# A change to a kernel

A Trainium2 kernel in raw Bass. Each change is traced through the code before it is run; then its result is given, and at the end why.

## The inputs

From the reference program:

~~~python
D_MODEL = 2048
BATCH = 1
SEQ = 256
DEPTH = 2
DEC_BATCH = 8
DEC_SEQ = 8
PAST_LEN = 2048
PAGE_SIZE = 128
BRANCH = D_MODEL // 2
N_BRANCH = 3
A_HEADS = 16
A_KV_HEADS = 4
A_HEAD_DIM = BRANCH // A_HEADS
A_GROUP = A_HEADS // A_KV_HEADS
WINDOW = 128
ROPE_THETA = 10000.0
POOL_WINDOWS = (2, 4, 8, 16)
POOL_GROUPS = 4
POOL_GROUP_DIM = BRANCH // POOL_GROUPS
POOL_HIST = 15
C_HEADS = 4
C_KEY = BRANCH // 2
C_DK = C_KEY // C_HEADS
C_DV = BRANCH // C_HEADS
C_GATE_RANK = 16
C_GATE_TAU = 16.0
GLA_CHUNK = 64
EPS = 1e-6
SPLITS = (BRANCH, A_KV_HEADS * A_HEAD_DIM, A_KV_HEADS * A_HEAD_DIM, BRANCH,
          BRANCH, BRANCH,
          C_KEY, C_KEY, BRANCH, C_GATE_RANK, BRANCH,
          N_BRANCH * D_MODEL)
IN_COLS = sum(SPLITS)
kernel_name = 'hybrid_swa_pool_gla_gated_step'
_drawn_inputs = setup_inputs
def setup_inputs(seed: int = 0) -> dict:
    key = jax.random.key(seed)
    ks = jax.random.split(key, 20)
    f32 = jnp.float32
    nrm = lambda k, shape: jax.random.normal(k, shape, dtype=f32)
    return {
        'x_prompt': nrm(ks[0], (BATCH, SEQ, D_MODEL)),
        'x_sample': nrm(ks[1], (DEC_BATCH, DEC_SEQ, D_MODEL)),
        'cache_a_k': nrm(ks[2], (DEPTH, DEC_BATCH, WINDOW, A_KV_HEADS, A_HEAD_DIM)),
        'cache_a_v': nrm(ks[3], (DEPTH, DEC_BATCH, WINDOW, A_KV_HEADS, A_HEAD_DIM)),
        'state_pool': nrm(ks[4], (DEPTH, DEC_BATCH, POOL_HIST, BRANCH)),
        'state_gla': nrm(ks[5], (DEPTH, DEC_BATCH, C_HEADS, C_DK, C_DV)),
        'norm_g': 1.0 + 0.02 * nrm(ks[6], (DEPTH, D_MODEL)),
        'w_in': nrm(ks[7], (DEPTH, D_MODEL, IN_COLS)) * D_MODEL ** -0.5,
        'q_norm_g': 1.0 + 0.02 * nrm(ks[8], (DEPTH, A_HEAD_DIM)),
        'k_norm_g': 1.0 + 0.02 * nrm(ks[9], (DEPTH, A_HEAD_DIM)),
        'sinks': nrm(ks[10], (DEPTH, A_HEADS)),
        'w_pool': nrm(ks[11], (DEPTH, POOL_GROUPS, POOL_GROUP_DIM, POOL_GROUP_DIM)) * POOL_GROUP_DIM ** -0.5,
        'pool_scale': 1.0 + 0.02 * nrm(ks[12], (DEPTH, BRANCH)),
        'w_gate_lr': nrm(ks[13], (DEPTH, C_GATE_RANK, C_KEY)) * C_GATE_RANK ** -0.5,
        'b_gate': 0.1 * nrm(ks[14], (DEPTH, C_KEY)),
        'gla_norm_g': 1.0 + 0.02 * nrm(ks[15], (DEPTH, C_DV)),
        'w_branch': nrm(ks[16], (DEPTH, N_BRANCH, BRANCH, D_MODEL)) * BRANCH ** -0.5,
        'w_out': nrm(ks[17], (DEPTH, D_MODEL, D_MODEL)) * D_MODEL ** -0.5,
    }
def setup_inputs(seed=0):
    import zlib
    import numpy as np
    out = dict(_drawn_inputs(seed))
    spreads = {}
    factors = {'q_norm_g': 58.575, 'sinks': 32.271, 'pool_scale': 7.561, 'gla_norm_g': 6.427}
    for name, (base, spread) in spreads.items():
        noise = np.random.default_rng([zlib.crc32(name.encode()), seed]).standard_normal(out[name].shape)
        drawn = base * np.exp(spread * noise) if base else spread * noise
        out[name] = __import__('jax').numpy.asarray(drawn.astype(out[name].dtype))
    for name, factor in factors.items():
        out[name] = (out[name] * factor).astype(out[name].dtype)
    return out
~~~

## The kernel

This version passes the check below. Parts that the changes do not touch are left out, as marked.

~~~python
from contextlib import ExitStack
import concourse.bass as bass
from concourse import mybir
F32 = mybir.dt.float32
F32R = mybir.dt.float32r
BF16 = mybir.dt.bfloat16
U8 = mybir.dt.uint8
ALU = mybir.AluOpType
ACT = mybir.ActivationFunctionType
AX = mybir.AxisListType
P = 128
DEPTH = 2
D = 2048
BRANCH = 1024
SEQ = 256
NB = 8
TS = 8
SMP = NB * TS
TOK = SEQ + SMP
KT_D = D // P
WINDOW = 128
HEADS = 16
KVH = 4
HD = 64
GH = 4
DK = 128
DV = 256
RANK = 16
# ... lines 29 to 31 left out
LEVELS = [1, 2, 4, 8, 16, 32, 64]
G_CQ, G_CK, G_CV, G_U, G_BZ, G_K, G_V, G_Q, G_CZ, G_AZ = 0, 2, 4, 8, 12, 16, 17, 18, 22, 26
# ... lines 34 to 36 left out
PAIRS = D // 256
# ... lines 38 to 41 left out
BR_A, BR_B, BR_C = 0, 1, 2
# ... lines 43 to 49 left out
LR_GROUP = LR_AT // 4
C_COS, C_SIN, C_IDENT, C_BLOCK, C_KEEP, C_INVC, C_BSEL, C_END = 0, 320, 640, 768, 896, 1216, 1280, 1288
R_NG, R_QG, R_KG, R_SINK, R_SSINK, R_PS, R_BG, R_GG, R_END = 0, 16, 17, 18, 34, 35, 43, 47, 49
def side_steps():
# ... lines 54 to 66 stand in the diff
    put(45, "second_chunk", 0, (0, 1, 2, 3))
    for k in range(8):
        put(53 + 2 * k, "sample_gla", k, (0, 1, 3))
    for k in range(2):
        put(69 + 2 * k, "gla_norm", k, (0, 1))
    put(72, "k_norm", 0, (2, 3))
    put(75, "kv_turn", 0, (2, 3))
# ... lines 74 to 88 stand in the diff
BANKS = {(n, k): banks for b in STEPS for n, k, banks in STEPS[b]}
# ... lines 90 to 100 stand in the diff
    return per_layer * l + k // STATES + 1
def slot_banks(j):
    return BANKS[("scores", j)]
def trunk(nc, ins, outs):
    with ExitStack() as ctx:
# ... lines 106 to 138 left out
        ones = place("ones", [P, P])
# ... lines 140 to 142 left out
        ta = place("ta", [P, 2, TOK])
# ... lines 144 to 156 left out
        o_c = place("o_c", [P, 8, TOK], at=mix0)
# ... lines 158 to 160 left out
        lev_e = place("lev_e", [P, GH, TOK], at=mix0 + 24 * T1)
        lev_k = place("lev_k", [P, GH, TOK], at=mix0 + 28 * T1)
# ... lines 163 to 174 left out
        squares = place("squares", [P, 4, TOK], at=part_c)
        w_gate = place("w_gate", [P, GH * DK], at=part_c + 12288 + 6144)
        cq = place("cq", [P, GH, TOK], at=part_a)
        ck = place("ck", [P, GH, TOK], at=part_a + 4 * T1)
# ... lines 179 to 185 left out
        side = ctx.enter_context(nc.psum_tensor("side", [P, 4, 512], F32))
# ... lines 187 to 192 left out
        step_done = sem("step_done")
        vec_done = sem("vec_done")
        act_done = sem("act_done")
        act_given = sem("act_given")
        gate_sigmoid = sem("gate_sigmoid")
        gated_hi = sem("gated_hi")
        exps_done = sem("exps_done")
        level_exp = sem("level_exp")
        level_k = sem("level_k")
# ... lines 202 to 233 left out
            def mark(self, *key):
                marks[key] = (self.s, self.value())
        def col(l, c, lo=0, hi=P):
            return par[lo:hi, l, c:c + 1]
        def two(t):
            return t.unsqueeze(1).to_broadcast([t.shape[0], 2, t.shape[1]])
# ... lines 240 to 248 left out
            return 2 * (BEATS * l + beat + 1)
        def segs(t3, B):
            n = TOK if B <= 4 else SEQ
            return t3[:, :, 0:n].rearrange("p h (a b) -> p h a b", b=2 * B), n // (2 * B)
# ... lines 253 to 258 stand in the diff
            v = Counted(dve, vec_done)
            given = [0]
            def from_act():
                given[0] += 1
                dve.wait_ge(act_given, loop_given[0] + given[0])
            loop_given = [0]
            free = [0]
            def split_lo(Q, s0):
                for s in range(2):
                    i = (2 * s0 + s) % 4
                    dve.wait_ge(hi_ready, Q * 2 + (s + 1))
                    dve.tensor_tensor(w_lo[i][:, :], raw[s0 % 4][:, 512 * s:512 * s + 512],
                                      w_hi[i][:, :].bitcast(F32), ALU.subtract).then_inc(lo_ready, 1)
# ... lines 272 to 304 left out
            def take(l, g):
                G = GROUPS * l + group_no(g)
                end = last_half(l, first_beat(g) + 3)
                r2 = two(rstd[:, :])
                if g < G_CK:
                    read_group(l, G, end, lambda ps: dve.scalar_tensor_tensor(
                        cq[:, 2 * g:2 * g + 2, :], ps, float(DK) ** -0.5, r2, ALU.mult, ALU.mult))
                elif g < G_CV:
                    i = 2 * (g - G_CK)
                    read_group(l, G, end, lambda ps: dve.tensor_tensor(ck[:, i:i + 2, :], ps, r2, ALU.mult))
                elif g < G_U:
                    i = 2 * (g - G_CV)
                    read_group(l, G, end, lambda ps: dve.tensor_tensor(o_c[:, i:i + 2, :], ps, r2, ALU.mult))
                elif g < G_BZ:
                    pool_pair(l, g - G_U, G, end)
                elif g in (G_K, G_V) or G_Q <= g < G_CZ:
                    dst = ta if g != G_V else tb
                    if g == G_Q:
                        dve.wait_ge(kv_out, 48 * l + 48)
                    read_group(l, G, end, lambda ps: dve.tensor_tensor(dst[:, :, :], ps, r2, ALU.mult))
                else:
                    gate_pair(l, g, G, end)
                marks[("taken", l, g)] = (main_free, G + 1)
                if g < G_U or G_K <= g < G_CZ:
                    settle_group(G)
            pool_src = [None]
            def pool_pair(l, gi, G, end):
# ... lines 332 to 337 left out
                for t in range(2):
# ... lines 339 to 341 left out
                    last = dve.tensor_tensor(out, ps[:, t, SEQ:TOK].rearrange("p (b t) -> p b t", t=TS),
# ... lines 343 to 345 left out
                last.then_inc(main_free, 1)
# ... lines 347 to 377 left out
            def gate_product(l, g):
                n, o, i = gated_parts(g)
                if g == G_AZ:
                    from_act()
                dve.wait_ge(gate_sigmoid, len(GATED) * l + GATED.index(g) + 1)
                tt(ta[:, :, :], ta[:, :, :], tc[:, :, :], ALU.mult)
                tt(ta[:, :, :], ta[:, :, :], o[:, i:i + 2, :], ALU.mult)
                v.mark("gated", l, g)
            def gate_low(l, g):
                n, o, i = gated_parts(g)
                dve.wait_ge(gated_hi, len(GATED) * l + GATED.index(g) + 1)
                v(dve.tensor_tensor(br_lo[n][:, i:i + 2, :], ta[:, :, :], br_hi[n][:, i:i + 2, :].bitcast(F32),
                                    ALU.subtract))
                v.settle()
                v.mark("branch", l, g)
            def log_decay(l):
                wait_step(l, "gate", 0)
# ... lines 395 to 398 left out
            def log_decay_sum(l):
# ... lines 400 to 402 left out
                stt(lev_q[:, :, :], lev_e[:, :, :], -1.0 / 16.0, lev_q[:, :, :], ALU.mult, ALU.add)
                for h in range(GH):
                    v(dve.tensor_tensor_scan(cb[:, h, :], keep, lev_q[:, h, :], 0.0, ALU.mult, ALU.add))
# ... lines 406 to 409 left out
                v.mark("decay", l, 0)
            def level_prep(l, k):
                B = LEVELS[k - 1]
                e4, n = segs(lev_e, B)
# ... lines 414 to 422 stand in the diff
                w = segs(lev_e, B)[1] * 2 * B
                dve.wait_ge(level_exp, 7 * l + k)
                v(dve.tensor_tensor(odd_blocks(lev_q, B, 0, w), odd_blocks(cq, B, 0, w), odd_blocks(lev_e, B, 0, w), ALU.mult))
                v.mark("level", l, k)
            def level_take(l, k):
                wait_step(l, "level", k)
                B = LEVELS[k - 1] if k else 0
                for c in range(3 if k <= 3 else 2):
                    rows, n = (P, P) if c < 2 else (SMP, SMP)
                    att = (att_p[:, c, :] if c < 2 else att_s[0:SMP, :]).rearrange("p (h t) -> p h t", h=GH)
                    mask = gmask[0:rows, k:k + 1, 0:n]
                    got = side[0:rows, c, 0:GH * (n // 2 if k else n)].rearrange("p (h t) -> p h t", h=GH)
                    if k:
                        att, mask = odd_blocks(att, B), odd_blocks(mask, B)
                        got = got.rearrange("p h (a b) -> p h a b", b=B)
                    mask = mask.to_broadcast([rows, GH] + list(att.shape[2:]))
# ... lines 439 to 443 left out
            def carry_prep(l):
                wait_step(l, "level", 7)
                dve.wait_ge(level_k, 7 * l + 7)
# ... lines 447 to 500 left out
            def rope_end(l, name, k):
# ... lines 502 to 505 left out
                if name == "q_norm":
                    for t in range(2):
                        for i in range(2):
                            rows = slice(HD * i, HD * i + HD)
# ... lines 510 to 513 left out
            def prompt_softmax(l, j):
                p, small = probs[j % 2], smalls[j % 2]
                b0, b1 = slot_banks(j)
                wait_step(l, "scores", j)
                p2 = p[:, :].rearrange("p (h k) -> p h k", h=2)
                late = p2[:, :, 0:256]
                early = p2[:, :, 256:384]
# ... lines 521 to 537 left out
            def prompt_probs(l, j):
                p, small = probs[j % 2], smalls[j % 2]
                p2 = p[:, :].rearrange("p (h k) -> p h k", h=2)
                late, early = p2[:, :, 0:256], p2[:, :, 256:384]
# ... lines 542 to 550 left out
            def sample_softmax(l, k):
                p, small = probs[k % 2], smalls[k % 2]
                b0, = BANKS[("sample_scores", k)]
                wait_step(l, "sample_scores", k)
# ... lines 555 to 581 left out
            def vector_part(l, beat):
# ... lines 583 to 593 left out
                if beat == 3:
                    from_act()
                if beat == LR_AT + 1:
# ... lines 597 to 599 left out
                    dve.tensor_tensor(ta[:, 0, :], group_psum(GROUPS * l + LR_GROUP)[:, 0, :], rstd[:, :],
                                      ALU.mult).then_inc(main_free, 1)
                    marks[("lr", l, 0)] = (main_free, GROUPS * l + LR_GROUP + 1)
                if beat == 12:
                    log_decay_sum(l)
                for g in gated_at(beat, 2):
# ... lines 606 to 616 stand in the diff
                for k in range(8):
                    if k and beat == 18 + 2 * k:
                        level_scale(l, k)
# ... lines 620 to 626 stand in the diff
                for name, k, _ in STEPS.get(beat, ()):
                    if name == "gate":
                        log_decay(l)
                    elif name == "level":
# ... lines 631 to 643 left out
                        gla_scale(l, k)
                    elif name in ("k_norm", "q_norm"):
                        rope_pair(l, name, k)
                    elif name == "scores":
# ... lines 648 to 653 stand in the diff
                if beat == 34:
                    carry_prep(l)
# ... lines 656 to 661 stand in the diff
                b = 0
                for jj in range(2):
                    for n in range(3):
                        for part in range(6):
                            split_lo(i * 36 + (Q0 + b + 2), Q0 + b + 2)
                            b += 1
                            if part == 3:
                                dve.wait_ge(half_used, i * 72 + 2 * (Q0 + b))
                                dve.tensor_tensor(ta[:, :, :], group_psum(G0), two(rstd[:, :]),
                                                  ALU.mult).then_inc(main_free, 1)
                        dve.wait_ge(half_used, i * 72 + 2 * (Q0 + b))
                        from_act()
                        dst = tc if n == 0 else ta
# ... lines 675 to 686 left out
            def out_body(l, i, py, last_layer):
                Q0 = BEATS * l + IN_BEATS + MIX_BEATS
                G0 = GROUPS * l + 1 + N_IN + 6 * PAIRS
                for jj in range(2):
# ... lines 691 to 697 left out
                    dve.tensor_tensor(y[:, :, :], y[:, :, :], group_psum(G0 + jj), ALU.add).then_inc(main_free, 1)
# ... lines 699 to 756 left out
        def _(act):
            a = Counted(act, act_done)
            def give(instruction):
                instruction.then_inc(act_given, 1)
                given[0] += 1
            given = [0]
            table = [None]
# ... lines 764 to 768 left out
            def split_hi(Q, s0):
                act.wait_ge(raw_in[s0 % 4], (Q - s0) * 4 + (16 * (s0 // 4) + 16))
                for s in range(2):
# ... lines 772 to 774 left out
                    act.activation(w_hi[i][:, :], raw[s0 % 4][:, 512 * s:512 * s + 512], ACT.Copy).then_inc(hi_ready, 1)
            def wait_step(l, name, k):
                act.wait_ge(step_done, N_STEPS * l + STEP_NO[(name, k)] + 1)
            def vec(*key):
                wait_mark(act, *key)
            act.dma_start(par[:, :, :], ins["params"]).then_inc(params_in, 16)
            for j in range(8):
                act.dma_start(x_first[:, 2 * j:2 * j + 2, :], ins["x_pairs"][j]).then_inc(x_in[j], 16)
# ... lines 783 to 798 left out
            def ext_fill(l, gi):
# ... lines 800 to 804 left out
                for t in range(2):
                    a(act.activation(ext[:, t, 0:HIST], hist[:, 2 * gi + t, 0:HIST], ACT.Copy))
                    last = act.activation(
                        ext[:, t, HIST + SEQ:EXT].rearrange("p (b t) -> p b t", t=HIST + TS)[:, :, 0:HIST],
                        hist[:, 2 * gi + t, HIST:].rearrange("p (b t) -> p b t", t=HIST), ACT.Copy)
                    if t == 0:
                        a(last)
                give(last)
            def hist_take(l, gi):
                vec("ext_full", l, gi)
                act.wait_ge(act_given, given[0])
                for t in range(2):
                    a(act.activation(hist[:, 2 * gi + t, 0:HIST], ext[:, t, SEQ:SEQ + HIST], ACT.Copy))
                    a(act.activation(
                        hist[:, 2 * gi + t, HIST:].rearrange("p (b t) -> p b t", t=HIST),
                        ext[:, t, HIST + SEQ:EXT].rearrange("p (b t) -> p b t", t=HIST + TS)[:, :, TS:], ACT.Copy))
                a.mark("hist", l, gi)
            def gate_high(l, g):
                n, g0 = (BR_B, G_BZ) if g < G_K else (BR_C, G_CZ) if g < G_AZ else (BR_A, G_AZ)
# ... lines 824 to 829 stand in the diff
                        first_x(j)
                if beat == 3:
                    act.wait_ge(rms_done, l + 1)
                    marks[("rms_taken", l, 0)] = inverse_root(rstd[:, :], rms_psum, 1.0 / D)
                if beat in (35, 38, 42, 46):
# ... lines 835 to 852 stand in the diff
                        vec("gate_in", l, 0)
                        a(act.activation(lev_e[:, :, :], lev_q[:, :, :], ACT.Abs))
                        a.settle()
                        a(act.activation(lev_e[:, :, :], lev_e[:, :, :], ACT.Exp, scale=-1.0))
                        a.settle()
                        act.activation(lev_e[:, :, :], lev_e[:, :, :], ACT.Ln, bias=1.0).then_inc(softplus_done, 1)
                    elif name == "v_turn_prompt":
                        wait_step(l, name, k)
                        a(act.activation(v_gla[:, 0:2, 256 * k:256 * k + 256],
                                         side[:, 3, :].rearrange("p (c n) -> p c n", c=2), ACT.Copy))
                        a.mark(name, l, k)
                    elif name == "v_turn_sample":
                        wait_step(l, name, k)
                        a(act.activation(v_gla[0:SMP, 2, 256 * k:256 * k + 256], side[0:SMP, 3, 0:256], ACT.Copy))
                        a.mark(name, l, k)
                    elif name == "k_turn":
# ... lines 869 to 895 left out
                    elif name in ("k_norm", "q_norm"):
# ... lines 897 to 901 left out
                        for q in range(4):
                            ins = act.activation(tc[32 * q:32 * q + 32, :, :], ta[32 * (q ^ 1):32 * (q ^ 1) + 32, :, :],
                                                 ACT.Copy)
                            if q == 3:
                                ins.then_inc(swapped, 1)
                            else:
                                a(ins)
                    elif name == "kv_turn":
# ... lines 910 to 912 left out
                        a(act.activation(v_tok[0:SMP, 2, :], side[0:SMP, 3, 0:256], ACT.Copy))
                        a.mark(name, l, k)
                    elif name == "scores":
                        p, small = probs[k % 2], smalls[k % 2]
                        use_ln_exp()
                        vec("masked", l, k)
                        for i in range(4):
                            lo, n = ((0, 256), (384, 256), (256, 128), (640, 128))[i]
                            a(act.activation(p[:, lo:lo + n], p[:, lo:lo + n], ACT.Exp, bias=small[:, 4 + i:5 + i],
                                             accum_out=small[:, 12 + i:13 + i]))
                        act.activation(small[:, 20:24], small[:, 8:12], ACT.Exp).then_inc(exps_done, 1)
                    elif name == "p_turn":
                        wait_step(l, name, k)
                        a(act.activation(probs[k % 2][:, :].rearrange("p (h k) -> p h k", h=2),
                                         side[:, banks[0]:banks[0] + 2, 0:384], ACT.Copy))
                        a.mark(name, l, k)
# ... lines 929 to 935 stand in the diff
                        use_ln_exp()
                        vec("sample_masked", l, k)
                        for i in range(2):
                            a(act.activation(p[:, 192 * i:192 * i + 192], p[:, 192 * i:192 * i + 192], ACT.Exp,
                                             bias=small[:, 4 + i:5 + i], accum_out=small[:, 12 + i:13 + i]))
                        act.activation(small[:, 20:22], small[:, 8:10], ACT.Exp).then_inc(exps_done, 1)
                    elif name == "sample_p_turn":
                        wait_step(l, name, k)
                        s3 = side[:, banks[0], :].rearrange("p (b n) -> p b n", b=4)
                        p3 = probs[k % 2][:, 0:512].rearrange("p (b n) -> p b n", b=4)
                        a(act.activation(p3[:, 0:2, :], s3[:, 0:2, :], ACT.Copy))
                        a(act.activation(p3[0:SMP, 2:4, :], s3[0:SMP, 2:4, :], ACT.Copy))
                        a.mark(name, l, k)
                    elif name == "sample_pv" and k == 3:
                        wait_step(l, name, k)
# ... lines 951 to 968 stand in the diff
                    a(act.activation(edge[:, :, 0:2], cb[:, :, 0:SEQ].rearrange("p h (a b) -> p h a b", b=P)[:, :, :, P - 1],
                                     ACT.Exp))
                    a(act.activation(edge[:, :, 2:], cb[:, :, SEQ:TOK].rearrange("p h (a b) -> p h a b", b=TS)[:, :, :, TS - 1],
                                     ACT.Exp))
                    give(act.activation(lev_e[:, :, :], cb[:, :, :], ACT.Exp))
                    vec("end_gap", l, 0)
                    give(act.activation(lev_e[:, :, :], lev_e[:, :, :], ACT.Exp))
                for k in range(2):
# ... lines 977 to 984 stand in the diff
                        act.wait_ge(s, n)
                        if name == "q_norm":
                            vec("roped", l, ("q_norm", k - 1) if k else ("k_norm", 0))
                        a(act.activation(tc[:, :, :], ta[:, :, :], ACT.Square))
                        a.mark("head_squares", l, (name, k))
            def mix_body(l, i):
# ... lines 991 to 993 left out
                for jj in range(2):
                    for n in range(3):
                        for part in range(6):
                            split_hi(i * 36 + (Q0 + b + 2), Q0 + b + 2)
                            b += 1
                            if part == 3:
                                act.wait_ge(main_free, i * 12 + (G0 + 6 * jj + 2 * n + 1))
                                act.activation(tb[:, :, :], ta[:, :, :], ACT.Sigmoid).then_inc(act_given, 1)
# ... lines 1002 to 1026 left out
        def _(sp):
            def load(Q, s0):
                if s0 >= 4:
                    sp.wait_ge(lo_ready, Q * 2 - 6)
                sp.dma_start(raw[s0 % 4][:, :], ins["w_stream"][bass.ds(Q, 1)].rearrange("a p n -> (a p) n")
                             if not isinstance(Q, int) else ins["w_stream"][Q]).then_inc(raw_in[s0 % 4], 16)
# ... lines 1033 to 1041 left out
        def _(pool):
            def load(dst, src, s):
                pool.dma_start(dst, src).then_inc(s, 16)
            def store_y(l, j):
                pool.wait_ge(main_free, GROUPS * l + 1 + N_IN + 6 * PAIRS + j + 1)
                load((outs["y"] if l == DEPTH - 1 else ins["y_mid"])[j], (ta, tb)[j % 2][:, :, :], y_out[j % 2])
            load(const[:, :], ins["consts"], consts_in)
            load(amask_p[:, :], ins["amask_p"], consts_in)
            load(amask_s[:, :], ins["amask_s"], consts_in)
            load(gmask_f[:, :, :], ins["gmask"], consts_in)
            for l in range(DEPTH):
                if l:
                    pool.wait_ge(half_used, last_half(l - 1, IN_BEATS + MIX_BEATS - 1))
                load(w_gate[0:RANK, :], ins["w_gate"][l], w_gate_in)
                load(w_pool[:, :, :], ins["w_pool"][l], w_pool_in)
                if l:
                    pool.wait_ge(half_used, last_half(l - 1, BEATS - 1))
                else:
                    wait_mark(pool, "masks", 0, 0)
                load(hist[:, :, :], ins["hist"][l], hist_in)
# ... lines 1062 to 1075 stand in the diff
                s, n = marks[("hist", l, 3)]
                pool.wait_ge(s, n)
                load(outs["hist"][l], hist[:, :, :], hist_out)
                wait_mark(pool, "second_state", l, 0)
                load(outs["state_p"][l], s1[:, :, :], s2_out)
                for k in range(8):
                    wait_mark(pool, "sample_state", l, k)
                    load(outs["state_s"][l, k], state[:, k % STATES, :, :], state_out[k % STATES])
                    if 1 <= k and k - 1 + STATES < 8:
                        m = k - 1
                        pool.wait_ge(state_out[m % STATES], 16 * state_load(l, m))
                        load(state[:, m % STATES, :, :], ins["state"][l, m + STATES], state_in[m % STATES])
                for m in range(8 - STATES, 8):
                    pool.wait_ge(state_out[m % STATES], 16 * state_load(l, m))
                load(cache_k[:, :, :, :], ins["cache_k"][l], caches_in)
                load(cache_v[:, :, :], ins["cache_v"][l], caches_in)
                wait_mark(pool, "roped", l, ("k_norm", 0))
# ... lines 1093 to 1117 left out
        def _(pe):
# ... lines 1119 to 1150 left out
            def mm(out, lhsT, rhs, start=True, stop=True):
                return pe.matmul(out, lhsT, rhs, start=start, stop=stop)
# ... lines 1153 to 1172 left out
            def side_step(l, name, k, banks):
                free_banks(l, (name, k))
                wm = lambda *key: wait_mark(pe, *key)
                if name == "gate":
# ... lines 1177 to 1179 left out
                    for h in range(GH):
                        last = mm(side[:, h, 0:TOK], w_gate[0:RANK, DK * h:DK * h + DK], ta[0:RANK, 0, :])
                elif name == "level":
                    if k == 0:
                        wm("taken", l, G_CV - 1)
                        wm("decay", l, 0)
                        kk, qq = ck, cq
                    else:
                        wm("level", l, k)
                        pe.wait_ge(level_k, 7 * l + k)
                        kk, qq = lev_k, lev_q
                    for c in range(3 if k <= 3 else 2):
                        lo, n = (P * c, P) if c < 2 else (SEQ, SMP)
                        for h in range(GH):
# ... lines 1194 to 1199 left out
                            last = mm(side[0:n, c, m * h:m * h + m], kk[:, h, lo:lo + n], q)
                elif name == "v_turn_prompt":
                    wm("taken", l, G_CV + k)
                    for c in range(2):
                        for t in range(2):
                            last = turn(side[:, 3, 256 * c + P * t:256 * c + P * t + P],
                                        o_c[:, 2 * k + t, P * c:P * c + P])
                elif name == "v_turn_sample":
                    for t in range(2):
                        last = turn(side[0:SMP, 3, P * t:P * t + P], o_c[:, 2 * k + t, SEQ:TOK])
                elif name == "k_turn":
                    wm("carry", l, 0)
                    for h in range(GH):
                        for c in range(2):
                            turn(side[:, c, DK * h:DK * h + DK], lev_k[:, h, P * c:P * c + P])
                        last = turn(side[0:SMP, 2, DK * h:DK * h + DK], lev_k[:, h, SEQ:TOK])
                elif name == "pool":
                    wm("diff", l, k)
                    pe.wait_ge(w_pool_in, 16 * l + 16)
                    for t in range(2):
                        for c in range(2):
                            last = mm(side[:, 2 + t, 0:TOK], w_pool[:, 2 * k + c, P * t:P * t + P], diff[:, c, :],
                                      c == 0, c == 1)
                elif name == "first_chunk":
# ... lines 1224 to 1229 left out
                    for c in range(8):
                        last = mm(side[:, 2 + c // 4, P * (c % 4):P * (c % 4) + P], v_gla[:, 0, P * c:P * c + P],
                                  att_p[:, 0, P * (c // 2):P * (c // 2) + P])
                elif name == "second_chunk":
# ... lines 1234 to 1238 left out
                    for h in range(GH):
                        last = mm(side[:, 2 + h // 2, 256 * (h % 2):256 * (h % 2) + 256],
                                  ko_tok[:, 1, DK * h:DK * h + DK], v_gla[:, 1, DV * h:DV * h + DV])
                elif name == "sample_gla":
# ... lines 1243 to 1245 left out
                    for t in range(2):
                        c = 2 * h + t
                        n = 32 * half
                        mm(side[:, 3, SMP * c + n:SMP * c + n + 32], v_gla[0:SMP, 2, P * c:P * c + P],
                           att_s[0:SMP, SMP * h + n:SMP * h + n + 32], True, False)
                        for b in range(4):
                            n = 32 * half + TS * b
                            mm(side[:, 3, SMP * c + n:SMP * c + n + TS], state[:, k % STATES, b, P * t:P * t + P],
                               lev_q[:, h, SEQ + n:SEQ + n + TS], False, b == 3)
                    for b in range(4):
                        last = mm(side[:, b // 2, 256 * (b % 2):256 * (b % 2) + 256], k_sel[0:SMP, b, :],
                                  v_gla[0:SMP, 2, DV * h:DV * h + DV])
# ... lines 1258 to 1265 stand in the diff
                        last = mm(side[:, 2 + t, 0:TOK], head_ones, tc[:, t, :])
                elif name == "kv_turn":
                    wm("taken", l, G_V)
                    for t in range(2):
                        for c in range(2):
                            turn(side[:, 2, 256 * c + P * t:256 * c + P * t + P], tb[:, t, P * c:P * c + P])
                        last = turn(side[0:SMP, 3, P * t:P * t + P], tb[:, t, SEQ:TOK])
                elif name == "scores":
                    wm("roped", l, ("q_norm", k // 2))
                    kt = k // 4
                    for i in range(2):
                        rows = slice(HD * i, HD * i + HD)
                        mm(side[:, banks[i], 0:256], q_a[rows, k, P:SEQ], k_a[rows, kt, 0:SEQ])
                        last = mm(side[:, banks[i], 256:384], q_a[rows, k, 0:P], k_a[rows, kt, 0:P])
                elif name == "p_turn":
                    wm("probs", l, k)
                    for i in range(2):
                        for c in range(3):
                            last = turn(side[:, banks[i], P * c:P * c + P],
                                        probs[k % 2][:, 384 * i + P * c:384 * i + P * c + P])
                elif name == "pv":
                    wm("p_turn", l, k)
                    wm("kv_turn", l, 0)
                    p = probs[k % 2]
                    for i in range(2):
                        kv = 2 * (k // 4) + i
# ... lines 1292 to 1298 stand in the diff
                elif name == "sample_scores":
                    pe.wait_ge(caches_in, 32 * l + 32)
                    for b in range(2):
                        for i in range(2):
                            qs = q_s[:, i, 2 * k + b, :, :, :].rearrange("p j g t -> p (j g t)")
                            out = side[64 * i:64 * i + 64, banks[0], 192 * b:192 * b + 192]
                            mm(out[:, 0:WINDOW], qs, cache_k[:, i, 2 * k + b, :])
                            last = mm(out[:, WINDOW:], qs, k_a[:, i, SEQ:TOK])
                elif name == "sample_p_turn":
                    wm("sample_probs", l, k)
                    p = probs[k % 2]
                    for b in range(2):
                        turn(side[:, banks[0], P * b:P * b + P], p[:, 192 * b:192 * b + WINDOW])
                        last = turn(side[0:SMP, banks[0], 256 + P * b:384 + P * b], p[:, 192 * b + WINDOW:192 * b + 192])
                elif name == "sample_pv":
                    wm("sample_p_turn", l, k)
                    p = probs[k % 2]
                    for b in range(2):
                        for kv in range(KVH):
                            rows = slice(HD * (kv % 2), HD * (kv % 2) + HD)
# ... lines 1319 to 1323 left out
                            last = mm(out, v_tok[0:SMP, 2, vc], p[0:SMP, 256 + P * b + 32 * kv:256 + P * b + 32 * kv + 32],
                                      False, True)
                last.then_inc(step_done, 1)
# ... lines 1327 to 1329 left out
            for l in range(DEPTH):
                for beat in range(IN_BEATS):
# ... lines 1332 to 1346 left out
                    if beat == 3:
# ... lines 1348 to 1350 left out
                        mm(rms_psum, ones[:, :], sq_sum[:, :]).then_inc(rms_done, 1)
                    for name, k, banks in STEPS.get(beat, ()):
                        side_step(l, name, k, banks)
                wait_mark(pe, "branch", l, G_AZ - 1)
# ... lines 1355 to 1413 left out
    for k, B in enumerate(LEVELS):
        gm[:, k + 1] = (i // (2 * B) == j // (2 * B)) & (i % (2 * B) < B) & (j % (2 * B) >= B)
    return c, am, asm, gm
def kernel(**inputs):
# ... lines 1418 to 1430 left out
    for l in range(DEPTH):
# ... lines 1432 to 1440 left out
        for i, n in enumerate(MIX_ORDER):
            mix[:, i, 0:4] = gates[:, :, :, n].transpose(3, 0, 2, 1, 4)
            rows = wbr[n][head_rows] if n == BR_A else wbr[n]
# ... lines 1444 to 1461 left out
    ck = x["cache_a_k"].reshape(DEPTH, NB, WINDOW, 2, P)
# ... lines 1463 to 1484 left out
    ins = {n: nc.dram_tensor(f"in_{n}", a.shape, mybir.dt.from_np(a.dtype), kind="ExternalInput").ap()
           for n, a in feeds.items()}
    ins["y_mid"] = nc.dram_tensor("y_mid", (PAIRS, P, 2, TOK), F32, kind="Internal").ap()
# ... lines 1488 to 1501 left out
~~~

## The check

Each version is built for the chip and then run in the instruction-level simulator with its race detector on. The run must end, and the outputs must be finite and agree with the reference within bounds. A version can fail by a data race, a semaphore race, a deadlock, NaN or inf, wrong values, a read of memory that it has not written, or a refusal by the build. The simulator fills memory that was never written with NaN and refuses most reads of bytes that still belong to an earlier tile. The race detector takes semaphore waits and drains, with what follows from them, as order. Queue order serves between TensorE's matmuls and transposes, except in the row-tile case below; on another engine it does not order a compute instruction's write after an earlier compute instruction's read, whatever the distance. It also counts as data races, when nothing orders them, two engines on one PSUM bank and 32-partition quadrant, reads included; two matmuls from different row tiles of one tiling mode into one bank and quadrant; and two Pool instructions in which different Q7 cores both read or both write the same 16 partitions, the cores being counted from each operand's start partition. A wait on an engine's compute instruction covers its earlier compute instructions. Most reads of SBUF or PSUM bytes last written under another tensor's name are refused, padding included.

## Change 1, to the kernel above

~~~diff
--- before.py
+++ after.py
@@ -54,13 +54,13 @@
     at = {}
     def put(beat, name, k, banks):
         at.setdefault(beat, []).append((name, k, banks))
-    put(10, "gate", 0, (0, 1, 2, 3))
+    put(10, "gate", 0, tuple(range(8)))
     for k in range(8):
         put(19 + 2 * k, "level", k, (0, 1, 2) if k <= 3 else (0, 1))
     for k in range(4):
         put(22 + 4 * k, "v_turn_prompt", k, (3,))
         put(23 + 4 * k, "v_turn_sample", k, (3,))
-    put(36, "k_turn", 0, (0, 1, 2))
+    put(37, "k_turn", 0, (0, 1, 2))
     for k in range(4):
         put(39 + 4 * k + k // 3, "pool", k, (2, 3))
     put(41, "first_chunk", 0, (0, 1, 2, 3))
@@ -74,15 +74,15 @@
     for k in range(4):
         put(79 + 4 * k, "q_norm", k, (2, 3))
     for j in range(8):
-        n, banks = (82 + 4 * j, (0, 1)) if j < 3 else (93 + 2 * (j - 3), ((2, 3), (0, 1))[(j - 3) % 2])
-        put(n, "scores", j, banks)
-        put(n + 2, "p_turn", j, banks)
-        put(n + 3, "pv", j, banks)
+        n, pair = (82 + 4 * j, 0) if j < 3 else (93 + 2 * (j - 3), (2, 0)[(j - 3) % 2])
+        put(n, "scores", j, (pair, pair + 1))
+        put(n + 3, "p_turn", j, (pair, pair + 1))
+        put(n + 4, "pv", j, (pair + 4, pair + 5))
     for k in range(4):
         n = 103 + 2 * k
-        put(n, "sample_scores", k, ((0,), (1,))[k % 2])
-        put(n + 2, "sample_p_turn", k, ((0,), (1,))[k % 2])
-        put(n + 3, "sample_pv", k, (2,))
+        put(n, "sample_scores", k, (k % 2,))
+        put(n + 3, "sample_p_turn", k, (k % 2, k % 2 + 4))
+        put(n + 4, "sample_pv", k, (2, 6))
     return at
 STEPS = side_steps()
 ORDER = [(n, k) for b in sorted(STEPS) for n, k, _ in STEPS[b]]
@@ -90,11 +90,11 @@
 STEP_NO = {s: i for i, s in enumerate(ORDER)}
 N_STEPS = len(ORDER)
 TAKE = {g: first_beat(g) + 3 for g in range(N_IN)}
-TAKE.update({27: 115, 28: 118})
+TAKE.update({27: 116, 28: 119})
 TAKEN_AT = {b: g for g, b in TAKE.items()}
 GATED = [g for g in range(N_IN) if G_BZ <= g < G_K or g >= G_CZ]
 def gated_at(beat, stage):
-    wait = {G_AZ: 3}
+    wait = {G_AZ: 4}
     return [g for g in GATED if TAKE[g] + wait.get(g, 0) + stage == beat and g != GATED[-1]]
 def state_load(l, k):
     per_layer = len(range(k % STATES, 8, STATES))
@@ -253,6 +253,8 @@
         def odd_blocks(t3, B, lo=0, hi=None):
             t4 = t3[:, :, lo:hi].rearrange("p h (a b) -> p h a b", b=2 * B)
             return t4[:, :, :, B:2 * B]
+        def even_blocks(t3, B, n):
+            return t3[:, :, 0:n].rearrange("p h (a b) -> p h a b", b=2 * B)[:, :, :, 0:B]
         block = ctx.enter_context(nc.Block())
         @block.vector
         def _(dve):
@@ -414,9 +416,7 @@
                 b4, _ = segs(cb, B)
                 if k > 1:
                     dve.wait_ge(level_k, 7 * l + k - 1)
-                for h in range(GH):
-                    v(dve.tensor_tensor(e4[:, h], b4[:, h],
-                                        b4[:, h, :, B - 1:B].to_broadcast([P, n, 2 * B]), ALU.subtract))
+                v(dve.tensor_tensor(e4, b4, b4[:, :, :, B - 1:B].to_broadcast([P, GH, n, 2 * B]), ALU.subtract))
                 v.mark("level_gap", l, k)
             def level_scale(l, k):
                 B = LEVELS[k - 1]
@@ -606,11 +606,8 @@
                     gate_low(l, g)
                 for g in gated_at(beat, 1):
                     gate_product(l, g)
-                if beat in TAKEN_AT:
+                if TAKEN_AT.get(beat, G_CZ) < G_CZ:
                     take(l, TAKEN_AT[beat])
-                if beat == TAKE[GATED[-1]]:
-                    gate_product(l, GATED[-1])
-                    gate_low(l, GATED[-1])
                 for gi in range(4):
                     if beat == TAKE[G_U + gi] + 1:
                         pool_diff(l, gi)
@@ -620,7 +617,8 @@
                 for name, k, _ in STEPS.get(beat - 1, ()):
                     if name in ("k_norm", "q_norm"):
                         rope_end(l, name, k)
-                    elif name == "scores":
+                for name, k, _ in STEPS.get(beat - 2, ()):
+                    if name == "scores":
                         prompt_probs(l, k)
                     elif name == "sample_scores":
                         sample_probs(l, k)
@@ -648,6 +646,11 @@
                         prompt_softmax(l, k)
                     elif name == "sample_scores":
                         sample_softmax(l, k)
+                if TAKEN_AT.get(beat, 0) >= G_CZ:
+                    take(l, TAKEN_AT[beat])
+                if beat == TAKE[GATED[-1]]:
+                    gate_product(l, GATED[-1])
+                    gate_low(l, GATED[-1])
                 for k in range(1, 8):
                     if beat == 17 + 2 * k:
                         level_prep(l, k)
@@ -656,6 +659,10 @@
                 for k in range(8):
                     if beat == 51 + 2 * k:
                         sample_sel(l, k)
+                if beat in (68, 70):
+                    from_act()
+                    v(dve.tensor_tensor(squares[:, 0:4:2, :], squares[:, 0:4:2, :], squares[:, 1:4:2, :], ALU.add))
+                    v.mark("squares", l, (beat - 68) // 2)
             def mix_body(l, i, py):
                 Q0 = BEATS * l + IN_BEATS
                 G0 = GROUPS * l + 1 + N_IN
@@ -824,6 +831,17 @@
                 i = 2 * (g - g0)
                 vec("gated", l, g)
                 act.activation(br_hi[n][:, i:i + 2, :], ta[:, :, :], ACT.Copy).then_inc(gated_hi, 1)
+            def gate_take(l, g):
+                if G_U <= g < G_BZ:
+                    hist_take(l, g - G_U)
+                if g in GATED:
+                    if g == G_CZ:
+                        vec("roped", l, ("q_norm", 3))
+                    vec("taken", l, g)
+                    act.activation(tc[:, :, :], ta[:, :, :], ACT.Sigmoid).then_inc(gate_sigmoid, 1)
+                    table[0] = None
+                if g == GATED[-1]:
+                    gate_high(l, g)
             def scalar_part(l, beat):
                 if l == 0 and beat < 2:
                     for j in range(4 + 2 * beat, 6 + 2 * beat):
@@ -835,18 +853,8 @@
                     ext_fill(l, {35: 0, 38: 1, 42: 2, 46: 3}[beat])
                 for g in gated_at(beat, 1):
                     gate_high(l, g)
-                if beat in TAKEN_AT:
-                    g = TAKEN_AT[beat]
-                    if G_U <= g < G_BZ:
-                        hist_take(l, g - G_U)
-                    if g in GATED:
-                        if g == G_CZ:
-                            vec("roped", l, ("q_norm", 3))
-                        vec("taken", l, g)
-                        act.activation(tc[:, :, :], ta[:, :, :], ACT.Sigmoid).then_inc(gate_sigmoid, 1)
-                        table[0] = None
-                    if g == GATED[-1]:
-                        gate_high(l, g)
+                if TAKEN_AT.get(beat, G_CZ) < G_CZ:
+                    gate_take(l, TAKEN_AT[beat])
                 for name, k, banks in STEPS.get(beat, ()):
                     if name == "gate":
                         use_ln_exp()
@@ -929,7 +937,7 @@
                     elif name == "pv":
                         wait_step(l, name, k)
                         a(act.activation(o_ab[:, k, 0:SEQ].rearrange("p (c t) -> p c t", c=2),
-                                         side[:, banks[0]:banks[0] + 2, 384:512], ACT.Copy))
+                                         side[:, banks[0] - 4:banks[0] - 2, 384:512], ACT.Copy))
                         a.mark(name, l, k)
                     elif name == "sample_scores":
                         p, small = probs[k % 2], smalls[k % 2]
@@ -951,18 +959,15 @@
                         give(act.activation(o_ab[:, :, SEQ:TOK], side[:, 2, :].rearrange("p (c n) -> p c n", c=8),
                                             ACT.Copy))
                         marks[(name, l, k)] = (act_given, given[0])
+                if TAKEN_AT.get(beat, 0) >= G_CZ:
+                    gate_take(l, TAKEN_AT[beat])
                 for k in range(1, 8):
                     if beat == 17 + 2 * k:
                         B = LEVELS[k - 1]
                         e4, n = segs(lev_e, B)
                         vec("level_gap", l, k)
-                        for h in range(GH):
-                            a(act.activation(e4[:, h, :, 0:B], e4[:, h, :, 0:B], ACT.Exp, scale=-1.0))
-                            ins = act.activation(e4[:, h, :, B:2 * B], e4[:, h, :, B:2 * B], ACT.Exp)
-                            if h == GH - 1:
-                                ins.then_inc(level_exp, 1)
-                            else:
-                                a(ins)
+                        a(act.activation(e4[:, :, :, 0:B], e4[:, :, :, 0:B], ACT.Exp, scale=-1.0))
+                        act.activation(e4[:, :, :, B:2 * B], e4[:, :, :, B:2 * B], ACT.Exp).then_inc(level_exp, 1)
                 if beat == 34:
                     vec("level", l, 7)
                     act.wait_ge(level_k, 7 * l + 7)
@@ -977,8 +982,7 @@
                     if beat == 68 + 2 * k:
                         if k:
                             wait_step(l, "gla_norm", 0)
-                        a(act.activation(squares[:, :, :], o_c[:, 4 * k:4 * k + 4, :], ACT.Square))
-                        a.mark("squares", l, k)
+                        give(act.activation(squares[:, :, :], o_c[:, 4 * k:4 * k + 4, :], ACT.Square))
                 for name, k, at in [("k_norm", 0, 70)] + [("q_norm", k, 77 + 4 * k) for k in range(4)]:
                     if beat == at:
                         s, n = marks[("taken", l, G_K if name == "k_norm" else G_Q + k)]
@@ -1062,14 +1066,16 @@
                 load(outs["k_window"][l], ins["cache_k_tok"][l, :, TS:WINDOW, :], window_out)
                 load(outs["new_v_s"][l, :, 0:WINDOW - TS, :], ins["cache_v_tok"][l, :, TS:WINDOW, :], window_out)
                 for k in range(1, 8):
-                    w = segs(lev_e, LEVELS[k - 1])[1] * 2 * LEVELS[k - 1]
+                    B = LEVELS[k - 1]
+                    w = segs(lev_e, B)[1] * 2 * B
                     s, n = marks[("taken", l, G_CV - 1)]
                     if k == 1:
                         pool.wait_ge(s, n)
                     else:
                         pool.wait_ge(step_done, N_STEPS * l + STEP_NO[("level", k - 1)] + 1)
                     pool.wait_ge(level_exp, 7 * l + k)
-                    pool.tensor_tensor(lev_k[:, :, 0:w], ck[:, :, 0:w], lev_e[:, :, 0:w], ALU.mult).then_inc(level_k, 1)
+                    kk, kc, ke = (z[:, :, 0:w] if k == 1 else even_blocks(z, B, w) for z in (lev_k, ck, lev_e))
+                    pool.tensor_tensor(kk, kc, ke, ALU.mult).then_inc(level_k, 1)
                 wait_mark(pool, "carry", l, 0)
                 for k in range(STATES):
                     load(state[:, k, :, :], ins["state"][l, k], state_in[k])
@@ -1258,8 +1264,7 @@
                 elif name == "gla_norm":
                     wm("squares", l, k)
                     for i in range(2):
-                        for t in range(2):
-                            last = mm(side[:, i, 0:TOK], ones[:, :], squares[:, 2 * i + t, :], t == 0, t == 1)
+                        last = mm(side[:, i, 0:TOK], ones[:, :], squares[:, 2 * i, :])
                 elif name in ("k_norm", "q_norm"):
                     wm("head_squares", l, (name, k))
                     for t in range(2):
@@ -1292,7 +1297,7 @@
                         rows = slice(HD * i, HD * i + HD)
                         vc = slice(HD * kv, HD * kv + HD)
                         n = 384 * i
-                        early, late = side[rows, banks[0], 384:512], side[rows, banks[1], 384:512]
+                        early, late = side[rows, banks[0] - 4, 384:512], side[rows, banks[1] - 4, 384:512]
                         mm(late, v_tok[:, 0, vc], p[:, n:n + P], True, False)
                         mm(late, v_tok[:, 1, vc], p[:, n + P:n + 2 * P], False, True)
                         last = mm(early, v_tok[:, 0, vc], p[:, n + 2 * P:n + 3 * P])
~~~

### Trace

1. Hunks in order.
 - `gate` claims banks `tuple(range(8))`, and `k_turn` moves from beat 36 to 37.
 - `scores` keeps a pair of banks; `p_turn` moves to n+3; `pv` moves to n+4 and claims `(pair + 4, pair + 5)`. The sample steps shift likewise, `sample_pv` claiming `(2, 6)`.
 - `TAKE` of 27 and 28 becomes 116 and 119; `wait` of `G_AZ` becomes 4.
 - `even_blocks` is new; `level_prep` becomes one subtract over four heads.
 - Takes of g >= `G_CZ` move behind the step loops on Vector and Scalar; `prompt_probs` runs two beats after `scores`.
 - Vector adds pairs of `squares` at beats 68 and 70; Scalar gives `act_given` for it; `gla_norm` needs one matmul per i.
 - Scalar's level exponentials become two instructions; Pool writes only even blocks of `lev_k` for k > 1.
 - The `pv` copy and matmuls use `banks[0] - 4`.

2. `level_prep`: `e4` and `b4` are [P, 4, n, 2B], with the broadcast stepping 0 in the last dim. That is three free dims, the form `odd_blocks` already gives `tensor_tensor`. For B=1, n=160; for B=4, n=40; for B=64, n=2. Scalar waits `vec("level_gap", l, k)` once, and only its last instruction increments `level_exp`, so the count stays 7 per layer. The new first Scalar instruction touches even blocks and the second odd blocks, which are disjoint. The waits on `level_exp` cover the earlier instruction too.

3. Are odd blocks of `lev_k` unwritten when PE reads `kk[:, h, lo:lo + n]`? At k=1, w=320 and the whole `lev_k[:, :, 0:w]` is written. At k=4, B=8 gives w=256, and only c < 2 is read. At k=7, B=64 likewise gives 256. Odd blocks hold finite level-1 products or older even-block products, and `gm` keeps only rows with `i % (2 * B) < B`, so they feed masked rows. Pool's `level_k` increments stay one per k. This one holds.

4. `squares`: Scalar gives at beat 68, Vector does `from_act()` at 68, adds planes 1 and 3 into 0 and 2, and marks. PE reads `squares[:, 2 * i, :]` behind `wm("squares", l, k)`. At beat 70 Scalar rewrites behind `wait_step(l, "gla_norm", 0)`, which follows both PE's read and, through PE's wait, Vector's add. The printed `from_act` sites at neighbouring beats show no reordering of gives: `ext_fill` is at 35 to 46, the carry gives at 34, and `sample_pv` is late. Sound.

5. `k_turn` at 37 still precedes `pool` at 39 and `first_chunk` at 41, and waits on `carry` from beat 34. Nothing there moves across a dependent step.

6. What do banks 4 to 7 mean? `side` is `[P, 4, 512]`, so only banks 0 to 3 exist. `pv` still writes `side[rows, banks[0] - 4, 384:512]`, while `scores` and `p_turn` use columns 0 to 383. So label b+4 stands for the last 128 columns of bank b: a split of one physical 2 KiB bank. The body of `free_banks` is left out; what it gets is `l` and the step's `(name, k)`, under which `BANKS` holds the label tuple.

7. First trips: j=0 has scores at 82 on (0, 1), p_turn at 85, pv at 86 on (4, 5). j=1 has scores at 86 on (0, 1). The puts run by j, so in beat 86 the order is pv(0), scores(1). PE ends pv(0) with `last.then_inc(step_done, 1)` and goes on to scores(1). Scalar, on that count, copies `side[:, 0:2, 384:512]` into `o_ab`.

8. Question: what holds scores(1) until that copy ends? Its printed wait is `wm("roped", l, ("q_norm", k // 2))`, for q_norm 0, satisfied for scores(0) already. By labels, the last user of 0 and 1 is p_turn(0); pv(0) has only 4 and 5. Before the change, pv(0) carried (0, 1), so its mark was the previous claim on that bank. Now the label sets are disjoint, and no printed line waits for `("pv", l, 0)`.

9. So PE writes columns 0 to 383 of banks 0 and 1 on all partitions while Scalar reads columns 384 to 511 of the same banks and quadrants. The Trainium skill's PSUM page states that different columns of one bank and quadrant still collide, and that software must guard by bank and quadrant. Vector's `prompt_softmax(1)`, which reads the same banks after scores(1), is unordered with Scalar's copy for the same reason.

10. It repeats: pv(1) and scores(2) share beat 90 on pair 0. pv(3) and scores(5) share beat 97 on pair 2. pv(5) and scores(7) share 101. `sample_p_turn` claims both halves, `(k % 2, k % 2 + 4)`, and `sample_pv` claims (2, 6), so those steps see whole banks.

11. `probs` slots: scores(5) and pv(3) both use slot 1, but pv(3) is earlier on PE and `prompt_softmax(5)` waits for step scores(5). No overwrite there.

12. Gated tail: take(28) is at 119, its product at 120, its `gate_low` at 119 + 2 = 121. A group is 256 columns by 2048 rows, four beats of 128 × 1024; thirty groups plus one low-rank beat suggest 121 input beats, 0 to 120, with take(29) at 120. `first_beat` and `IN_BEATS` are left out, so this is inferred. The printed beats agree: the q_norm squares at 77 + 4k follow takes at 76 + 4k.

13. If so, in beat 120 Vector runs `gate_product(28)`, then take(29), writing `ta` while Scalar's `gate_high(28)` still reads it; no gate_low(28), with its wait on `gated_hi`, stands between. Previously 118 + 2 = 120 put `gate_low` ahead of take(29). It might then never run, leaving part of `br_lo` without its residual and its "branch" mark unset. `gate_pair` is left out, so a wait inside it is not visible. Whether PE waits on that mark is also unseen.

14. For `G_AZ`, the wait of 4 matches `sample_pv` moving from 112 to 113, so `from_act` keeps its distance.

15. Weighing: the bank-half split orders columns but not banks, and is met in layer 0 at beat 86. The `ta` overwrite at beat 120 is a second fault, also an unordered access, with a missing residual behind it. A build failure from an unset mark is possible but rests on unseen lines. The forecast is a data race, first as PE's scores(1) against Scalar's pv(0) copy in banks 0 and 1.

Verdict before the run: it fails with a data race (chance of passing: 7 in 100).

### Result

The version failed with a data race.

~~~text
PsumBankConflict: PSUM bank conflict (core 0): Activation READ(side) and the earlier PE WRITE(side) both use PSUM bank 4, partitions 0-31, and nothing orders them: the earlier instruction is PE instruction #2403 and engine Activation is only synchronized with PE instructions through #2401.
Prior Instruction I-10716 :  PE Matmult out=[dt.float32@side_set+256:[[2048, 128], [1, 128]]] in=[dt.float32@k_a_100_set:[[640, 64], [1, 128]], dt.float32@q_a_95_set+320:[[2560, 64], [1, 128]]] start_tensor_calc=True stop_tensor_calc=True tile_size=(64, 128) tile_position=(0, 0) 
Current Instruction I-5040 : ACT Activation wait:S[step_done]>=41 out=[dt.float32@o_ab_94_set:[[2560, 128], [1, 256]]] in=[dt.float32@side_set+384:[[2048, 128], [512, 2], [1, 128]], 0, 1, 0] func=ActivationFunctionType.Copy  update:S[act_done]++1
~~~

## Trying a fix

Steps 7 to 9 found it: layer 0, beat 86. Act I-5040 is the copy for `pv`(0), `step_done` 41; PE I-10716, #2403 (`side` +256), belongs to `scores`(1). Labels 4 to 7 name no bank of `side`; real labels must return everywhere.

~~~diff
--- before.py
+++ after.py
@@ -55,5 +55,5 @@
     def put(beat, name, k, banks):
         at.setdefault(beat, []).append((name, k, banks))
-    put(10, "gate", 0, tuple(range(8)))
+    put(10, "gate", 0, (0, 1, 2, 3))
     for k in range(8):
         put(19 + 2 * k, "level", k, (0, 1, 2) if k <= 3 else (0, 1))
@@ -78,10 +78,10 @@
         put(n, "scores", j, (pair, pair + 1))
         put(n + 3, "p_turn", j, (pair, pair + 1))
-        put(n + 4, "pv", j, (pair + 4, pair + 5))
+        put(n + 4, "pv", j, (pair, pair + 1))
     for k in range(4):
         n = 103 + 2 * k
         put(n, "sample_scores", k, (k % 2,))
-        put(n + 3, "sample_p_turn", k, (k % 2, k % 2 + 4))
-        put(n + 4, "sample_pv", k, (2, 6))
+        put(n + 3, "sample_p_turn", k, (k % 2,))
+        put(n + 4, "sample_pv", k, (2,))
     return at
 STEPS = side_steps()
@@ -938,5 +938,5 @@
                         wait_step(l, name, k)
                         a(act.activation(o_ab[:, k, 0:SEQ].rearrange("p (c t) -> p c t", c=2),
-                                         side[:, banks[0] - 4:banks[0] - 2, 384:512], ACT.Copy))
+                                         side[:, banks[0]:banks[0] + 2, 384:512], ACT.Copy))
                         a.mark(name, l, k)
                     elif name == "sample_scores":
@@ -1298,5 +1298,5 @@
                         vc = slice(HD * kv, HD * kv + HD)
                         n = 384 * i
-                        early, late = side[rows, banks[0] - 4, 384:512], side[rows, banks[1] - 4, 384:512]
+                        early, late = side[rows, banks[0], 384:512], side[rows, banks[1], 384:512]
                         mm(late, v_tok[:, 0, vc], p[:, n:n + P], True, False)
                         mm(late, v_tok[:, 1, vc], p[:, n + P:n + 2 * P], False, True)
~~~

With real labels, `free_banks` likely makes `scores`(1) wait for the copy of `pv`(0). In every shared beat `pv` is put first on PE and Scalar, so that wait closes no cycle. The later beats stay: `p_turn` still follows `prompt_probs`, and `probs` slots are reused behind `step_done`. The main risk is the gated tail of step 13; the printed q_norm beats suggest two low-rank beats, which would put `gate_low` of 28 in the last input beat, before take 29. Chance of passing: 80 in 100.

The patched version passed the check.

The run passes, with the guess about the left-out `free_banks` borne out; the patch was not run on a chip. It cures the fault and gives up only the booking by column halves; the later beats and regrouped takes stay. "real labels must return everywhere" is too strong: `gate`, `sample_p_turn` and `sample_pv` also booked their real banks, so the fault was the `pv` label, and its offsets go with it. No hunk was run alone.

## Why change 1 failed

The Trainium skill's PSUM page, like the race detector, counts two engines at once in one bank and quadrant as a collision, whatever the columns; a booking split by columns therefore does not keep them apart. Before the change `pv` carried the pair that `scores` carries, so the next `scores` on that pair waited for Scalar's copy. Sharing a beat is harmless once the labels meet. On a chip an overlap raises `PSUM_COLLISION` and spoils reads, per that page (not run).

The trace in hindsight. Steps 6 to 9 decided it, and they hold; steps 12 and 13, and the second fault that step 15 takes from them, do not. Steps 6 and 8 rested on the left-out `free_banks`; the results bear out that it gives no order between disjoint labels. Step 9's Vector conflict rests on partly unprinted lines and the message does not show it.

Step 12 miscounts, in lines that are left out (`first_beat`, `IN_BEATS`). Apart from 27 and 28, a group is taken on its last beat, `first_beat(g) + 3`, and the low-rank part is taken at `LR_AT + 1`, so the low-rank part likely takes two beats, not one. That gives 122 input beats, 0 to 121, q_norm takes at 77 + 4k and the take of 29 at 121.

One beat would also put Scalar's `gate_high` for `G_AZ` at 112 in the passing kernel, ahead of the `sample_pv` give of that same beat on which its product waits: a deadlock in a kernel that passed. So the `ta` fault of step 13 is not there. `gate_low` for 28 runs at 119 + 2 = 121, inside the input beats and ahead of the take of 29 in that beat. The patched version keeps those beats and passes.

To carry over. When a change books a PSUM bank by columns, map each label back to its physical bank and check that different engines' accesses to one quadrant of it, reads included, still wait for each other, since collisions go by bank and quadrant.
